# A change to a kernel

A Trainium2 kernel in raw Bass. Each change is traced through the code before it is run; then its result is given, and at the end why.

## The inputs

From the reference program:

~~~python
D_MODEL = 1024
BATCH = 1
SEQ = 1024
DEPTH = 1
DEC_BATCH = 8
DEC_SEQ = 1
PAST_LEN = 8192
PAGE_SIZE = 128
GDN_HEAD_DIM = 128
GDN_WIDTH = D_MODEL // 2
GDN_HEADS = GDN_WIDTH // GDN_HEAD_DIM
GDN_CHUNK = 64
CONV_WIDTH = 4
S5_CH_PER_GROUP = 16
S5_WIDTH = D_MODEL - GDN_WIDTH
S5_GROUPS = S5_WIDTH // S5_CH_PER_GROUP
S5_STATE = 64
MIX_WIDTH = GDN_WIDTH + S5_WIDTH
QKV_WIDTH = 3 * GDN_WIDTH
IN_COLS = QKV_WIDTH + GDN_WIDTH + 2 * GDN_HEADS + S5_WIDTH
N_EXPERTS = 16
N_EXPERT_GROUPS = 4
EXPERTS_PER_GROUP = N_EXPERTS // N_EXPERT_GROUPS
TOP_K = 2
D_EXPERT = 256
NORM_EPS = 1e-6
kernel_name = 'hymba_gdn_s5_grouped_moe_step'
~~~

The reference program's inputs, by name, type and shape:

~~~text
x_prompt: float32 [1, 1024, 1024]
x_sample: float32 [8, 1, 1024]
c_prompt: float32 [1, 1024]
c_sample: float32 [8, 1024]
state_conv: float32 [1, 8, 3, 1536]
state_gdn: float32 [1, 8, 4, 128, 128]
state_s5_re: float32 [1, 8, 32, 64]
state_s5_im: float32 [1, 8, 32, 64]
norm1_g: float32 [1, 1024]
norm2_g: float32 [1, 1024]
w_ada: float32 [1, 1024, 6144]
b_ada: float32 [1, 6144]
w_in: float32 [1, 1024, 2568]
conv_w: float32 [1, 4, 1536]
a_log: float32 [1, 4]
dt_bias: float32 [1, 4]
gdn_norm_g: float32 [1, 128]
s5_lambda_re: float32 [1, 32, 64]
s5_lambda_im: float32 [1, 32, 64]
s5_log_dt: float32 [1, 32]
s5_b_re: float32 [1, 32, 64, 16]
s5_b_im: float32 [1, 32, 64, 16]
s5_c_re: float32 [1, 32, 16, 64]
s5_c_im: float32 [1, 32, 16, 64]
s5_d: float32 [1, 512]
s5_glu_w: float32 [1, 512, 512]
s5_glu_b: float32 [1, 512]
s5_norm_g: float32 [1, 512]
w_out: float32 [1, 1024, 1024]
w_router: float32 [1024, 16]
b_router: float32 [16]
w_gate: float32 [1, 16, 1024, 256]
w_up: float32 [1, 16, 1024, 256]
w_down: float32 [1, 16, 256, 1024]
final_g: float32 [1024]
~~~

## The kernel

This version passes the check below. Parts that the changes do not touch are left out, as marked.

~~~python
from contextlib import ExitStack
import concourse.bass as bass
from concourse import mybir
ALU = mybir.AluOpType
ACT = mybir.ActivationFunctionType
AX = mybir.AxisListType
F32 = mybir.dt.float32
I32 = mybir.dt.int32
U32 = mybir.dt.uint32
P = 128
D = 1024
KD = D // P
SEQ = 1024
NT = SEQ // P
DEC = 8
T = SEQ + DEC
# ... lines 17 to 29 left out
SEG = T // 3
# ... lines 31 to 34 left out
    def did(self, ins, name=None):
        ins.then_inc(self.sem, 1)
        self.n += 1
        if name is not None:
            self.at[name] = self.n
    def wait(self, eng, name):
        eng.wait_ge(self.sem, self.at.get(name, 1))
    def drain(self, eng):
        if self.n:
            eng.wait_ge(self.sem, self.n)
def emit(nc, A, O, marks):
# ... lines 46 to 52 left out
    with ctx:
        sb = lambda name, shape, dt=F32: ctx.enter_context(nc.sbuf_tensor(name, shape, dt))
        ps = [ctx.enter_context(nc.psum_tensor(f"bank{i}", [P, 512], F32)) for i in range(8)]
        ident = sb("ident", [P, P])
        vecT = sb("vecT", [P, 117])
        modT = sb("modT", [P, 48, 9])
        hT = sb("hT", [P, KD, T])
        tail = sb("tail", [P, MQ, 3 + DEC])
        small = sb("small", [P, 64])
        cT = sb("cT", [P, KD, 9])
# ... lines 63 to 65 left out
        def room(flat):
            at = [0]
            def part(rows, *shape):
                size = 1
                for n in shape:
                    size *= n
                v = flat[0:rows, at[0]:at[0] + size]
                at[0] += size
                assert at[0] <= flat.shape[1]
                if len(shape) == 2:
                    v = v.rearrange("p (a b) -> p a b", b=shape[1])
                elif len(shape) == 3:
                    v = v.rearrange("p (a b c) -> p a b c", b=shape[1], c=shape[2])
                return v
            return part
# ... lines 81 to 103 left out
        qkvT = msb("qkvT", [P, MQ, T])
# ... lines 105 to 110 left out
        w_ring = s2.enter_context(nc.sbuf_tensor("w_ring", [P, 2, KD, 512], F32))
        w_gates = s2.enter_context(nc.sbuf_tensor("w_gates", [P, KD, 8], F32))
        pre = s2.enter_context(nc.sbuf_tensor("pre", [P, 2, 3 + T], F32))
# ... lines 114 to 124 left out
        gate_rows = scratch(8, T)
# ... lines 126 to 136 left out
        ada_row, cP = early(P, 2, 512), early(P, KD, 32)
        A1 = Q1.rearrange("p q n -> p (q n)")[:, 0:72].rearrange("p (k n) -> p k n", k=KD)
# ... lines 139 to 150 left out
        with nc.Block() as block:
            @block.sync
            def _(sp):
                def load_ada(h):
                    for k in range(KD):
# ... lines 156 to 195 left out
            def _(t):
# ... lines 197 to 199 left out
                for k in range(KD):
# ... lines 201 to 214 left out
                def ada(h):
# ... lines 216 to 220 left out
                    for k in range(KD):
                        if k % 2 == 0:
                            t.wait_ge(ada_land[h][k // 2], 32)
                        for n in range(2):
                            j = 32 * (2 * n + k % 2)
                            mm = t.matmul(ps[6][j:j + 32, :], cP[:, k, :], ada_in(h, k)[:, n, :], start=(k < 2), stop=(k >= KD - 2))
# ... lines 227 to 242 left out
                def qkv(m, s, ks):
                    q = m // 4
                    for k in ks:
                        mm = t.matmul(ps[3 * (m % 2) + s][:, 0:SEG], w_ring[:, q % 2, k, (m % 4) * P:(m % 4 + 1) * P],
                                      hT[:, k, s * SEG:(s + 1) * SEG], start=(k == 0), stop=(k == KD - 1))
                    return mm
                def modulated(h):
                    dve.wait(t, f"hT{h}")
                    act.wait(t, f"hT{h}")
                lo, hi = range(4), range(4, KD)
# ... lines 253 to 273 left out
                for m in range(2, MQ):
# ... lines 275 to 280 left out
                    for s in range(3):
                        mm = qkv(m, s, range(KD))
# ... lines 283 to 287 left out
                for x in range(3):
                    for k in range(KD):
                        mm = t.matmul(ps[x][0:8, 0:SEG], w_gates[:, k, :], hT[:, k, x * SEG:(x + 1) * SEG], start=(k == 0), stop=(k == KD - 1))
# ... lines 291 to 302 left out
                for step in range(2):
                    q = 3 + step
                    t.wait_ge(w_land[q % 2], 16 * (q // 2 + 1))
                    for i in range(9):
# ... lines 307 to 310 left out
                        for k in range(KD):
                            if i == NT:
                                tok = hT[:, k, SEQ:T]
                            elif step == 0:
                                tok = hT[:, k, i * P:(i + 1) * P]
                            else:
                                tok = hT[:, k, i:SEQ:LAGS]
                            mm = t.matmul(ps[b % 4][0:n, :], tok, w_ring[:, q % 2, k, :],
                                          start=(k == 0), stop=(k == KD - 1))
# ... lines 320 to 338 left out
            def _(a):
# ... lines 340 to 351 left out
                def root(part, name):
                    dve.wait(a, "ms" + name)
                    act.did(a.activation(small[:, part], small[:, part], ACT.Sqrt), "rms" + name)
                def evict(i):
                    n = P if i < NT else DEC
                    pe.wait(a, f"xT0_{i}")
                    act.did(a.activation(hT[:, 0:4, i * P:i * P + n], ps[i % 3][:, :].rearrange("p (k n) -> p k n", k=4)[:, :, 0:n], ACT.Copy), f"ev0_{i}")
# ... lines 359 to 368 left out
                for h in range(2):
# ... lines 370 to 374 left out
                    for k in (4 * h + 1, 4 * h + 3):
                        act.did(a.activation(hT[:, k, 0:SEQ], hT[:, k, 0:SEQ], ACT.Identity, scale=A1[:, k, 0:1], bias=modT[:, k, 0:1]), f"hT{h}")
                for m in range(MQ):
# ... lines 378 to 382 left out
                    for s in range(3):
                        act.did(a.activation(pre[:, m % 2, 3 + s * SEG:3 + (s + 1) * SEG],
                                             ps[3 * (m % 2) + s][:, 0:SEG], ACT.Copy), f"pre{m}")
# ... lines 386 to 392 left out
                for b in range(18):
# ... lines 394 to 400 left out
                    elif b == 3:
                        pe.wait(a, "Q")
                        act.did(a.activation(Q1[:, :, :].rearrange("p q n -> p (q n)"), ps[5][:, :], ACT.Copy))
                        act.did(a.activation(Q2[:, :, :].rearrange("p q n -> p (q n)"), ps[7][:, :], ACT.Copy), "Q")
                        pe.wait(a, "x0")
                        act.did(a.activation(X0[:, :, :].rearrange("p g (x b) -> p x b g", x=2),
                                             ps[4][:, 0:256].rearrange("p (x b g) -> p x b g", x=2, b=4), ACT.Copy), "X0")
# ... lines 408 to 411 left out
                    elif i < NT:
                        act.did(a.activation(V[:, :, i, :], ps[b % 4][:, :].rearrange("p (g c) -> p g c", c=CH), ACT.Copy), f"zu{b}")
                    else:
                        act.did(a.activation(Vd[:, :], ps[b % 4][0:n, :], ACT.Copy), f"zu{b}")
# ... lines 416 to 465 left out
            def _(v):
# ... lines 467 to 469 left out
                turned = ps[7][:, 0:72].rearrange("p (k n) -> p k n", k=KD)
# ... lines 471 to 482 left out
                def evict(i):
                    n = P if i < NT else DEC
                    pe.wait(v, f"xT1_{i}")
                    dve.did(v.tensor_copy(hT[:, 4:KD, i * P:i * P + n], ps[3 + i % 3][:, :].rearrange("p (k n) -> p k n", k=4)[:, :, 0:n]), f"ev1_{i}")
# ... lines 487 to 498 left out
                def modulation(h):
# ... lines 500 to 513 left out
                    for k in (4 * h, 4 * h + 2):
                        dve.did(v.tensor_scalar(hT[:, k, 0:SEQ], hT[:, k, 0:SEQ], A1[:, k, 0:1], modT[:, k, 0:1], ALU.mult, ALU.add))
                    dve.did(v.tensor_tensor(hT[:, ks, SEQ:T], hT[:, ks, SEQ:T], A1[:, ks, 1:9], ALU.mult))
                    dve.drain(v)
                    dve.did(v.tensor_tensor(hT[:, ks, SEQ:T], hT[:, ks, SEQ:T], modT[:, ks, 1:9], ALU.add), f"hT{h}")
# ... lines 519 to 524 left out
                for m in range(MQ):
                    act.wait(v, f"pre{m}")
                    w = [vecT[:, CONVW + i * MQ + m:CONVW + i * MQ + m + 1] for i in range(CW)]
                    y, yd = qkvT[:, m, 0:SEQ], qkvT[:, m, SEQ:T]
                    dve.did(v.tensor_copy(tail[:, m, :], pre[:, m % 2, SEQ:3 + T]))
                    dve.did(v.tensor_scalar(yd, convd[:, m, 0, :], w[0], None, ALU.mult))
                    dve.did(v.tensor_scalar(y, pre[:, m % 2, 0:SEQ], w[0], None, ALU.mult))
                    for i in range(1, CW):
                        dve.drain(v)
                        old = convd[:, m, i, :] if i < 3 else pre[:, m % 2, 3 + SEQ:3 + T]
# ... lines 535 to 630 left out
        sqT = t3("sqT", [P, T])
# ... lines 632 to 640 left out
        Y, vb, kTn, at, qg, kd = (hT[:, :, :].rearrange("p k t -> p (k t)")[:, n * 1024:(n + 1) * 1024]
# ... lines 642 to 646 left out
        SLOTS = 2 * T // P + EXPERTS
        REGION = -(-T // P)
        BLOCKS = EXPERTS * REGION + 4
        h2_d = dram("h2_d", (T, D))
# ... lines 651 to 657 left out
        with nc.Block() as block:
# ... lines 659 to 702 left out
            def _(t):
                for m in range(2 * HEADS):
                    (dve if m % 2 else act).wait(t, f"sq{m}")
                    for x in range(3):
                        mm = t.matmul(ps[2 + x][0:8, 0:SEG], pick[:, m, :], hT[:, m, x * SEG:(x + 1) * SEG], start=(m == 0), stop=(m == 2 * HEADS - 1))
# ... lines 708 to 837 left out
            def _(a):
                for m in range(0, 2 * HEADS, 2):
                    act.did(a.activation(hT[:, m, :], qkvT[:, m, :], ACT.Square), f"sq{m}")
# ... lines 841 to 851 left out
                for x in range(3):
                    act.did(a.activation(sqT[0:8, x * SEG:(x + 1) * SEG], ps[2 + x][0:8, 0:SEG], ACT.Copy), "ss_rows")
# ... lines 854 to 858 left out
                def scan_u(c):
                    if c >= 0:
                        for l in range(2):
                            pe.wait(a, f"u{c}_{l}")
                            act.did(a.activation(u[:, l].rearrange("p h n -> p (h n)"), ps[6 + l][:, 256:512], ACT.Copy), f"u{c}_{l}")
                def flat(x):
                    return x.rearrange("p h n -> p (h n)")
                for c in range(NT):
# ... lines 867 to 875 left out
                    for l in range(2):
                        pe.wait(a, f"kTn{c}_{l}")
                        act.did(a.activation(flat(kTn[:, b, l]), ps[3 * l + 2][:, 0:256], ACT.Copy), f"kTn{c}_{l}")
                    scan_u(c - 1)
                    for l in range(2):
                        pe.wait(a, f"N{c}_{l}")
                        act.did(a.activation(flat(N[:, l]), ps[3 * l + 2][:, 0:256], ACT.Copy), f"N{c}_{l}")
                    for l in range(2):
                        pe.wait(a, f"NL2_{c}_{l}")
                        act.did(a.activation(NL2[:, l].rearrange("p k h n -> p (k h n)"), ps[3 * l][:, :], ACT.Copy), f"NL2_{c}_{l}")
                    for l in range(2):
                        pe.wait(a, f"NL4_{c}_{l}")
                        act.did(a.activation(NL4[:, l].rearrange("p k h n -> p (k h n)"), ps[3 * l][:, :], ACT.Copy), f"NL4_{c}_{l}")
                    for l in range(2):
                        pe.wait(a, f"L8_{c}_{l}")
                        act.did(a.activation(flat(L8[:, l]), ps[3 * l][:, 0:256], ACT.Copy), f"L8_{c}_{l}")
                    for l in range(2):
                        pe.wait(a, f"X{c}_{l}")
                        act.did(a.activation(flat(Xi[:, l]), ps[3 * l + 1][:, 0:256], ACT.Copy), f"X{c}_{l}")
                    for k in range(1, 4):
                        for l in range(2):
                            pe.wait(a, f"Z{k}_{c}_{l}")
                            act.did(a.activation(flat(Zi[:, l]), ps[3 * l][:, 0:256], ACT.Copy), f"Z{k}_{c}_{l}")
                scan_u(NT - 1)
            @block.vector
            def _(v):
                v.wait_ge(hp_land, 32)
                dve.did(v.tensor_tensor(sp_t[:, 0], gates[:, :, 4:8], bc(hp[:, 0, :], [P, 9, HEADS], 1), ALU.add), "absx")
                for m in range(1, 2 * HEADS, 2):
                    dve.did(v.tensor_tensor(hT[:, m, :], qkvT[:, m, :], qkvT[:, m, :], ALU.mult), f"sq{m}")
# ... lines 906 to 998 left out
        hflat = hT[:, :, :].rearrange("p k t -> p (k t)")
# ... lines 1000 to 1010 left out
        with nc.Block() as block:
# ... lines 1012 to 1020 left out
            def _(g):
# ... lines 1022 to 1027 left out
                for h in range(HEADS):
                    for col, m in ((kcol, HEADS + h), (qcol, h)):
                        pool.did(g.tensor_tensor(col[:, h], bc(qkvT[:, m, SEQ:T], [P, DEC, DEC]), d8, ALU.mult), "cols")
            @block.scalar
            def _(a):
# ... lines 1033 to 1035 left out
                for i in range(9):
# ... lines 1037 to 1041 left out
                    act.did(a.activation(hT[:, 0:HEADS, i * P:i * P + n], ps[i % 4][:, :].rearrange("p (h n) -> p h n", h=HEADS)[:, :, 0:n],
                                         ACT.Copy, scale=vecT[:, GNG:GNG + 1]), f"oT{i}")
            @block.tensor
            def _(t):
# ... lines 1046 to 1053 left out
                for h in range(HEADS):
                    t.transpose(ps[0][0:DEC, h * P:(h + 1) * P], qkvT[:, 2 * HEADS + h, SEQ:T], ident[:, :])
                    mm = t.transpose(ps[1][0:DEC, h * P:(h + 1) * P], qkvT[:, HEADS + h, SEQ:T], ident[:, :])
# ... lines 1057 to 1152 left out
        y1T = t4("y1T", [P, 4, T])
# ... lines 1154 to 1175 left out
        ada_col = [y1T[:, :, :].rearrange("p k n -> p (k n)")[:, 0:KD * 512].rearrange("p (k n) -> p k n", k=KD),
                   hT[:, 4:8, :].rearrange("p k n -> p (k n)")[:, 0:KD * 512].rearrange("p (k n) -> p k n", k=KD)]
# ... lines 1178 to 1186 left out
        with nc.Block() as block:
# ... lines 1188 to 1209 left out
            def _(g):
# ... lines 1211 to 1233 left out
                for q in range(4):
                    gs, Es = slice(q * NG, (q + 1) * NG), Es2[:, q % 2]
                    for bnk in range(2):
                        dve.wait(g, f"rot{q}_{bnk}")
                        part = slice(4 * bnk, 4 * bnk + 4)
                        pool.did(g.tensor_tensor(zin[:, part], zin[:, part], z2[:, part], ALU.add), f"zin{q}_{bnk}")
# ... lines 1240 to 1247 left out
            def _(t):
                pool.wait(t, "clear")
                for q in range(4):
# ... lines 1251 to 1296 left out
                    for c in (2 * q, 2 * q + 1):
                        t.wait_ge(ada_col_land[c % 2], 16 * (q + 1))
                        for k in range(KD):
                            mm = t.matmul(ps[4 + c % 2][0:9, :], cT[:, k, :], ada_col[c % 2][:, k, :], start=(k == 0), stop=(k == KD - 1))
# ... lines 1301 to 1329 left out
            def _(a):
                for q in range(4):
# ... lines 1332 to 1334 left out
                    for bnk in range(2):
                        src = ps[bnk][:, :].rearrange("p (g n) -> p g n", g=4)
                        part = slice(4 * bnk, 4 * bnk + 4)
                        act.did(a.activation(BM[:, part, :], src, ACT.Copy))
                        act.did(a.activation(BS[:, part, 0:ST], src[:, :, ST:P], ACT.Copy))
                        act.did(a.activation(BS[:, part, ST:P], src[:, :, 0:ST], ACT.Copy, scale=-1.0), f"BM{q}")
# ... lines 1341 to 1343 left out
                    for bnk in range(2):
                        act.did(a.activation(U[:, 4 * bnk:4 * bnk + 4, :].rearrange("p g n -> p (g n)"), ps[2 + bnk][:, :], ACT.Copy))
                    act.did(a.activation(Ud[:, :, :, :].rearrange("p g v b -> p (g v b)"), ps[6][:, 0:2 * NG * DEC], ACT.Copy), f"U{q}")
                    pe.wait(a, f"x1_{q}")
                    act.did(a.activation(X1[:, :, q * NG:(q + 1) * NG].rearrange("p b g -> p g b"),
                                         ps[7][:, 0:NG * DEC].rearrange("p (g b) -> p g b", g=NG), ACT.Copy), f"x1_{q}")
                    pool.wait(a, f"zin{q}_1")
                    for c in range(2):
                        pe.wait(a, f"ada{2 * q + c}")
                        act.did(a.activation(ada_row[:, c * 512:(c + 1) * 512], ps[4 + c][0:9, :], ACT.Copy), f"ada_row{q}")
# ... lines 1354 to 1362 left out
                act.did(a.activation(prow[:, :], ps[0][0:GROUPS, 0:P], ACT.Copy))
                act.did(a.activation(xrow[:, :, :].rearrange("p x n -> p (x n)"), ps[1][:, 0:256], ACT.Copy), "states")
            @block.vector
            def _(v):
# ... lines 1367 to 1407 left out
                for q in range(4):
# ... lines 1409 to 1420 left out
                    for bnk in range(2):
                        part = slice(4 * bnk, 4 * bnk + 4)
                        src, turned = (ps[x + bnk][:, :].rearrange("p (g n) -> p g n", g=4) for x in (0, 2))
                        tt(zin[:, part], src, Ec[:, part, 1:NCH + 1], ALU.mult)
                        tt(z2[:, part], turned, Es[:, part, 1:NCH + 1], ALU.mult, f"rot{q}_{bnk}")
# ... lines 1426 to 1447 left out
        w_out = sb("w_out", [P, KD, D])
        w_r = sb("w_r", [P, KD, EXPERTS])
# ... lines 1450 to 1458 left out
        with nc.Block() as block:
            @block.sync
            def _(sp):
                sp.dma_start(glu_w[:, :, :], A["s5_glu_w"][0].rearrange("(k p) n -> p k n", p=P)).then_inc(g_land, 16)
                sp.dma_start(glu_b[:, :], A["s5_glu_b"][0:1, :].to_broadcast([P, GW])).then_inc(g_land, 16)
                sp.dma_start(w_out[:, :, :], A["w_out"][0].rearrange("(k p) n -> p k n", p=P)).then_inc(land6, 16)
# ... lines 1465 to 1495 left out
            def _(a):
                for i in range(9):
                    n = P if i < NT else DEC
                    pe.wait(a, f"y1T{i}")
                    act.did(a.activation(y1T[:, :, i * P:i * P + n], ps[i % 2][:, :].rearrange("p (k n) -> p k n", k=4)[:, :, 0:n], ACT.Copy), f"y1T{i}")
# ... lines 1501 to 1514 left out
            def _(v):
# ... lines 1516 to 1534 left out
                for i in range(9):
                    n = P if i < NT else DEC
                    pe.wait(v, f"oT{i}")
                    dst = hT[:, 4:8, i:SEQ:LAGS] if i < NT else hT[:, 4:8, SEQ:T]
                    dve.did(v.tensor_tensor(dst, ps[4 + i % 2][:, :].rearrange("p (k n) -> p k n", k=4)[:, :, 0:n],
                                            bc(vecT[:, SNG:SNG + 4], [P, 4, n]), ALU.mult), f"oT{i}")
        s5s.close()
        s6 = ctx.enter_context(ExitStack())
        t6 = lambda name, shape, dt=F32: s6.enter_context(nc.sbuf_tensor(name, shape, dt))
        H2 = t6("H2", [P, 9, D])
        rowsP = V[:, :, :, :].rearrange("p g k c -> p (g k c)")[:, 0:3 * D].rearrange("p (n d) -> p n d", n=3)
        rowsD = Yt[0:DEC, :, :].rearrange("p i n -> p (i n)")[:, 0:3 * D].rearrange("p (n d) -> p n d", n=3)
        r6 = room(small_room[:, :])
        A2 = r6(P, KD, 9)
        h2T = V[:, :, :, :].rearrange("p g k c -> p (g k c)")[:, 3 * D:4 * D].rearrange("p (k n) -> p k n", k=KD)
        EE = [P, 9, EXPERTS]
        wgu = w_out[:, :, :].rearrange("p k n -> p (k n)").rearrange("p (b k n) -> p b k n", b=2, k=KD)
        wdn = y1T[:, :, :].rearrange("p k n -> p (k n)")[:, 0:4 * D].rearrange("p (b k n) -> p b k n", b=2, k=2)
        wg_v = A["w_gate"][0].rearrange("e (k p) f -> e p k f", p=P)
        wu_v = A["w_up"][0].rearrange("e (k p) f -> e p k f", p=P)
        wd_v = A["w_down"][0].rearrange("e (k p) d -> e p k d", p=P)
        gu_in, dn_in = ([sem(f"{n}_even"), sem(f"{n}_odd")] for n in ("gate_up_land", "down_land"))
        def load_gate_up(sp, e, b):
            for dst, src in ((wgu[:, b, :, 0:FE], wg_v), (wgu[:, b, :, FE:2 * FE], wu_v)):
                sp.dma_start(dst, src[bass.ds(e, 1)].rearrange("o p k f -> (o p) k f")).then_inc(gu_in[b], 16)
        def load_down(sp, e, b):
            sp.dma_start(wdn[:, b], wd_v[bass.ds(e, 1)].rearrange("o p k d -> (o p) k d")).then_inc(dn_in[b], 16)
        ids, spot = r6(P, 9).bitcast(I32), r6(P, 9, 2).bitcast(U32)
        h2_out = sem("h2_out")
        lg, sel, oh1, oh2 = (r6(*EE) for _ in range(4))
        cnt, before = r6(*EE), r6(P, 10, EXPERTS)
        mk, tmp = r6(*EE), r6(*EE)
        ebase = r6(P, EXPERTS)
        pair = r6(P, 36, 3)
        pmax = r6(P, 36, 2)
        gsum, gtop = r6(P, 9, 4), r6(P, 9, 4)
        col = r6(P, 8, 9)
        rank_e = r6(P, 16)
        S2_ = SLOTS + 2
        sidx = r6(P, S2_, EXPERTS)
        cmp_ = r6(P, S2_, EXPERTS)
        ex = r6(P, 5, EXPERTS)
# ... lines 1577 to 1582 stand in the diff
        GT1, SH2, SC2, GT2 = 16, 24, 32, 40
        moe_room = room(H2[:, :, :].rearrange("p i d -> p (i d)"))
        xin = [moe_room(P, D) for p in range(2)]
        xT = [moe_room(P, KD, P) for p in range(2)]
        sg = [moe_room(P, FE) for p in range(2)]
        hh_ = [moe_room(P, FE) for p in range(2)]
        aT = [moe_room(P, 2, P) for p in range(2)]
        yo = [moe_room(P, D) for p in range(2)]
        who = [r6(P, 1).bitcast(I32) for p in range(2)]
        y_done = sem("y_done")
        who_in = [sem(f"who_in{p}") for p in range(2)]
        listed = sem("listed")
        x_in, y_out = ([sem(f"{n}{p}") for p in range(2)] for n in ("x_in", "y_out"))
        y_half, xT_half = sem("y_half"), sem("xT_half")
        xT_ps, xT_sb, gu_ps, silu_sb, h_sb, aT_ps, aT_sb, dn_ps, y_sb = (sem(n) for n in (
            "xT_ps", "xT_sb", "gu_ps", "silu_sb", "h_sb", "aT_ps", "aT_sb", "dn_ps", "y_sb"))
        ids_v, ys_v = (x.rearrange("(s p) d -> s p d", p=P) for x in (ids_d, ys_d))
        PAIRS = SLOTS // 2
        def pairs(eng, body, tail=None):
            used = eng.value_load(exp_t[0:1, EXPERTS:EXPERTS + 1], min_val=EXPERTS // 2, max_val=PAIRS)
            body(0)
            with eng.Fori(1, PAIRS) as it:
                with eng.If(it < used):
                    body(it)
            if tail is not None:
                tail(*(eng.value_load(exp_t[0:1, EXPERTS + n:EXPERTS + n + 1], min_val=n * EXPERTS // 2 - 1, max_val=n * PAIRS - 1) for n in (1, 2)))
        vrows = V[:, :, :, :].rearrange("p g k c -> p (g k c)")
        yn, gt2P, fg = vrows[:, 0:2 * D].rearrange("p (b d) -> p b d", b=2), vrows[:, 2 * D:3 * D], vrows[:, 3 * D:4 * D]
        gt2D = Yt[0:DEC, :, :].rearrange("p i n -> p (i n)")[:, 3 * D:4 * D]
        hflat2, wflat = (x[:, :, :].rearrange("p k t -> p (k t)") for x in (hT, w_out))
        sq8 = hflat2[:, 0:2 * D].rearrange("p (b d) -> p b d", b=2)
        sqj = hflat2[:, 2 * D:3 * D]
        diag = hflat2[:, 3 * D:3 * D + 512].rearrange("p (b j n) -> p b j n", b=2, j=2)
        YA = 6
        ya = [(wflat[:, 2 * n * D:2 * (n + 1) * D] if n < 4 else hflat2[:, 2 * (n - 2) * D:2 * (n - 1) * D]).rearrange("p (j d) -> p j d", j=2) for n in range(YA)]
        fland, ygot, y_fin = sem("fland"), [sem(f"ygot{n}") for n in range(YA)], [sem(f"y_fin{n}") for n in range(2)]
        fpe, fact, fdve = steps("s8_pe"), steps("s8_act"), steps("s8_dve")
        def moe_sync(sp):
# ... lines 1621 to 1655 left out
        def moe_tensor(t):
# ... lines 1657 to 1659 left out
            def transposes(it, p, s):
# ... lines 1661 to 1663 left out
                for k in range(KD):
# ... lines 1665 to 1684 left out
            def body(it):
                for p in range(2):
# ... lines 1687 to 1694 left out
                    for k in range(KD):
                        mm = t.matmul(ps[2 + p][:, :], xT[p][:, k, :], wgu[:, bass.ds(buf, 1), k, :].rearrange("p o n -> p (o n)"),
                                      start=(k == 0), stop=(k == KD - 1))
# ... lines 1698 to 1710 left out
        def moe_scalar(a):
            def out(it, p, s):
# ... lines 1713 to 1715 left out
                a.activation(yo[p][:, 0:512], ps[5][:, :], ACT.Copy).then_inc(y_half, 1)
                a.activation(yo[p][:, 512:D], ps[6][:, :], ACT.Copy).then_inc(y_sb, 1)
# ... lines 1718 to 1730 left out
            def tail(it, s):
                out(it, 1, s)
                for p in range(2):
                    a.wait_ge(y_out[p], it * 16 + 16)
                    a.activation(sg[p][:, 0:1], sg[p][:, 0:1], ACT.Copy).then_inc(silu_sb if p == 0 else y_done, 1)
# ... lines 1736 to 1772 left out
        def fin_gpsimd(g):
            dve.wait(g, "pos")
            g.wait_ge(y_done, 1)
            for i in range(9):
                n = P if i < NT else DEC
                if i >= YA:
                    fpe.wait(g, f"mix{i - YA}")
                for j in range(2):
                    g.indirect_dma_start(ya[i % YA][0:n, j, :], None, ys_d, bass.IndirectOffsetOnAxis(ap=pos[0:n, i, j:j + 1], axis=0)).then_inc(ygot[i % YA], 16)
        def fin_tensor(t):
            for i in range(9):
# ... lines 1784 to 1792 left out
                fpe.did(mm, f"mix{i}")
        def fin_scalar(a):
            dve.wait(a, "combine")
            def diagonals(i):
                if i >= 2:
                    fpe.wait(a, f"mix{i - 2}")
                for j in range(2):
                    fact.did(a.activation(diag[:, i % 2, j, :], ident[:, :], ACT.Copy, scale=combine[:, i, j:j + 1]), f"diag{i}")
# ... lines 1801 to 1809 left out
                        diagonals(i + 2)
                if 1 <= i < 10:
                    n = P if i - 1 < NT else DEC
                    fdve.wait(a, f"ms{i - 1}")
                    fact.did(a.activation(small[0:n, 9 + i:10 + i], small[0:n, 9 + i:10 + i], ACT.Sqrt), f"rms{i - 1}")
        def fin_vector(v):
            act.wait(v, "gt2")
            v.wait_ge(fland, 16)
            for i in range(11):
                if i < 9:
                    n = P if i < NT else DEC
                    gt = gt2P if i < NT else gt2D
                    mix = sq8[0:n, i % 2, :]
                    fpe.wait(v, f"mix{i}")
                    for half_ in range(2):
                        c = slice(half_ * 512, (half_ + 1) * 512)
                        fdve.did(v.tensor_tensor(mix[:, c], ps[4 + 2 * (i % 2) + half_][0:n, :], gt[0:n, c], ALU.mult), f"g{i}")
                    fdve.drain(v)
                    fdve.did(v.tensor_tensor(X2[0:n, i, :], X2[0:n, i, :], mix, ALU.add), f"x{i}")
                if 1 <= i < 10:
                    m = P if i - 1 < NT else DEC
                    fact.wait(v, f"ss{i - 1}")
                    fdve.did(v.tensor_scalar(small[0:m, 9 + i:10 + i], small[0:m, i - 1:i], 1.0 / D, EPS, ALU.mult, ALU.add), f"ms{i - 1}")
                if 2 <= i < 11:
                    m = P if i - 2 < NT else DEC
                    fact.wait(v, f"rms{i - 2}")
                    fdve.did(v.reciprocal(small[0:m, 18 + i:19 + i], small[0:m, 8 + i:9 + i]))
                    j = i - 2
                    if j >= 2:
                        v.wait_ge(y_fin[j % 2], 16 * (j // 2))
                    fdve.drain(v)
                    fdve.did(v.scalar_tensor_tensor(out=yn[0:m, j % 2, :], in0=X2[0:m, j, :], scalar=small[0:m, 20 + j:21 + j], in1=fg[0:m, :],
                                                   op0=ALU.mult, op1=ALU.mult), f"yn{j}")
        with nc.Block() as block:
            @block.sync
            def _(sp):
                for e in range(2):
                    load_down(sp, e, e)
# ... lines 1848 to 1854 stand in the diff
                    sp.dma_start(h2_d[i * P:i * P + n, :], H2[0:n, i, :]).then_inc(h2_out, 16)
                pe.wait(sp, "lg8")
                sp.dma_start(fg, A["final_g"].unsqueeze(0).to_broadcast([P, D])).then_inc(fland, 16)
                moe_sync(sp)
                fin_sync(sp)
            @block.gpsimd
            def _(g):
                pool.did(g.memset(upx[:, :], 1.0))
                pool.did(g.memset(ones_m[:, :], 1.0))
                pool.did(g.memset(lg[:, :, :], 0.5))
                pool.did(g.memset(valid[:, :], 0.0))
                pool.did(g.memset(before[:, 0, :], 0.0))
                pool.drain(g)
                pool.did(g.memset(valid[0:DEC, :], 1.0))
                for e in range(16):
# ... lines 1870 to 1875 stand in the diff
                pool.drain(g)
                pool.did(g.affine_select(out=upx[:, :], in_=upx[:, :], compare_op=ALU.is_gt, fill=0.0, base=0,
                                         pattern=[[1, P]], channel_multiplier=-1), "consts")
                g.wait_ge(ids_clear, 16)
                for r, tiles in enumerate(ROUTED):
                    dve.wait(g, f"pos{r}")
                    for i in tiles:
                        n = P if i < NT else DEC
                        for j in range(2):
                            g.indirect_dma_start(ids_d, bass.IndirectOffsetOnAxis(ap=spot[0:n, i, j:j + 1], axis=0), ids[0:n, i:i + 1], None).then_inc(scat, 16)
                moe_gpsimd(g)
                fin_gpsimd(g)
            def route_T(t, i):
                n = P if i < NT else DEC
                dve.wait(t, f"H2_{i}")
                if i >= 1:
                    act.wait(t, f"h2T{i - 1}")
                for k in range(KD):
                    mm = t.transpose(ps[4 + k // 4][:, (k % 4) * P:(k % 4) * P + n], H2[0:n, i, k * P:(k + 1) * P], ident[0:n, 0:n])
                pe.did(mm, f"h2T{i}")
            def route(t, i):
                n = P if i < NT else DEC
                act.wait(t, f"h2T{i}")
                if i >= 1:
                    act.wait(t, f"lg{i - 1}")
                for k in range(KD):
                    mm = t.matmul(ps[6][0:n, 0:EXPERTS], h2T[:, k, 0:n], w_r[:, k, :], start=(k == 0), stop=(k == KD - 1))
                pe.did(mm, f"lg{i}")
            def ranks(t, r):
                lo, hi = ROUTED[r][0], ROUTED[r][-1] + 1
                dve.wait(t, f"cnt{r}")
                if r > 0:
                    dve.wait(t, f"pos{r - 1}")
                t.matmul(ps[7][:, 0:(hi - lo) * EXPERTS], upx[:, :], cnt[:, lo:hi, :].rearrange("p i e -> p (i e)"), start=True, stop=False)
                pe.did(t.matmul(ps[7][:, 0:(hi - lo) * EXPERTS], ones_m[:, :], before[:, lo:hi, :].rearrange("p i e -> p (i e)"), start=False, stop=True), f"ranks{r}")
            @block.tensor
            def _(t):
                dve.wait(t, "A2")
                for n, base in enumerate((GT1, None, SH2)):
                    for half_ in range(2):
                        b = 2 * n + half_
                        for k in range(4 * half_, 4 * half_ + 4):
                            src = A2[:, k, :] if base is None else modT[:, base + k, :]
                            mm = t.matmul(ps[b % 4][:, (k % 4) * P:(k % 4 + 1) * P], src[:, 0:1].to_broadcast([P, P]), ident[:, :], start=True, stop=True)
                        for k in range(4 * half_, 4 * half_ + 4):
                            src = A2[:, k, :] if base is None else modT[:, base + k, :]
                            mm = t.matmul(ps[4 + b % 4][0:DEC, (k % 4) * P:(k % 4 + 1) * P], src[:, 1:9], ident[:, :], start=True, stop=True)
                        pe.did(mm, f"row{b}")
                        if b >= 3:
                            act.wait(t, f"row{b - 3}")
# ... lines 1926 to 1944 stand in the diff
                ranks(t, 2)
                route_T(t, 8)
                route(t, 8)
                for half_ in range(2):
                    for k in range(4):
                        mm = t.matmul(ps[half_][:, k * P:(k + 1) * P], modT[:, GT2 + 4 * half_ + k, 0:1].to_broadcast([P, P]), ident[:, :], start=True, stop=True)
                        mm = t.matmul(ps[2 + half_][0:DEC, k * P:(k + 1) * P], modT[:, GT2 + 4 * half_ + k, 1:9], ident[:, :], start=True, stop=True)
                pe.did(mm, "gt2")
                ranks(t, 3)
                dve.wait(t, "pos3")
                pe.did(t.matmul(ps[5][:, 0:EXPERTS], ones_m[:, :], before[:, 9, :], start=True, stop=True), "total")
                moe_tensor(t)
                fin_tensor(t)
            @block.scalar
            def _(a):
                for b in range(6):
                    n, half_ = b // 2, b % 2
                    pe.wait(a, f"row{b}")
                    act.did(a.activation(rowsP[:, n, half_ * 512:(half_ + 1) * 512], ps[b % 4][:, :], ACT.Copy))
                    act.did(a.activation(rowsD[:, n, half_ * 512:(half_ + 1) * 512], ps[4 + b % 4][0:DEC, :], ACT.Copy), f"row{b}")
                def route_copy(i):
                    n = P if i < NT else DEC
                    pe.wait(a, f"h2T{i}")
                    for half_ in range(2):
                        act.did(a.activation(h2T[:, 4 * half_:4 * half_ + 4, 0:n],
                                             ps[4 + half_][:, :].rearrange("p (k n) -> p k n", k=4)[:, :, 0:n], ACT.Copy), f"h2T{i}")
                def scores(i):
                    n = P if i < NT else DEC
                    pe.wait(a, f"lg{i}")
                    act.did(a.activation(lg[0:n, i, :], ps[6][0:n, 0:EXPERTS], ACT.Sigmoid), f"lg{i}")
# ... lines 1975 to 1983 stand in the diff
                    act.did(a.activation(small[0:n, 10 + i:11 + i], small[0:n, 10 + i:11 + i], ACT.Sqrt), f"rms{i}")
                for i in (7, 8):
                    route_copy(i)
                    scores(i)
                pe.wait(a, "gt2")
                for half_ in range(2):
                    c = slice(half_ * 512, (half_ + 1) * 512)
                    act.did(a.activation(gt2P[:, c], ps[half_][:, :], ACT.Copy))
                    act.did(a.activation(gt2D[:, c], ps[2 + half_][0:DEC, :], ACT.Copy), "gt2")
                moe_scalar(a)
                fin_scalar(a)
            @block.vector
            def _(v):
                def tt(out, x, y, op, name=None):
                    dve.drain(v)
                    dve.did(v.tensor_tensor(out, x, y, op), name)
                dve.did(v.tensor_scalar(A2[:, :, :], modT[:, SC2:SC2 + 8, :], 1.0, None, ALU.add))
                tt(A2[:, :, :], A2[:, :, :], bc(vecT[:, N2G:N2G + 8], [P, 8, 9]), ALU.mult, "A2")
                act.wait(v, "row5")
                v.wait_ge(land6, 48)
                pool.wait(v, "consts")
                dve.did(v.memset(ex[:, 3, :], 1.0))
                def choose(r):
                    lo, hi = ROUTED[r][0], ROUTED[r][-1] + 1
                    n, g = hi - lo, 4 * (hi - lo)
                    act.wait(v, f"lg{hi - 1}")
                    shape, one, two = [P, n, EXPERTS], oh1[:, lo:hi, :], oh2[:, lo:hi, :]
                    sl, m_ = sel[:, lo:hi, :], mk[:, lo:hi, :]
                    pr, pm = pair[:, 0:g, :], pmax[:, 0:g, :]
                    gs_, gt_ = gsum[:, 0:n, :], gtop[:, 0:n, :]
                    dve.did(v.tensor_tensor(sl, lg[:, lo:hi, :], bc(b_r[:, :], shape, 1), ALU.add))
                    x4 = sl.rearrange("p i (g a b) -> p (i g) a b", a=2, b=2)
                    dve.drain(v)
                    dve.did(v.tensor_tensor(pm, x4[:, :, :, 0], x4[:, :, :, 1], ALU.max))
                    dve.did(v.tensor_tensor(pr[:, :, 0:2], x4[:, :, :, 0], x4[:, :, :, 1], ALU.add))
                    tt(pr[:, :, 2], pm[:, :, 0], pm[:, :, 1], ALU.add)
                    dve.drain(v)
                    dve.did(v.tensor_reduce(gs_.rearrange("p i g -> p (i g)"), pr, AX.X, ALU.max))
# ... lines 2022 to 2030 left out
                    dve.did(v.tensor_scalar(gt_, gt_, 1e30, -1e30, ALU.mult, ALU.add))
                    tt(sl.rearrange("p i (g r) -> p (i g) r", r=4), sl.rearrange("p i (g r) -> p (i g) r", r=4),
                       gt_.rearrange("p i g -> p (i g)").unsqueeze(2).to_broadcast([P, g, 4]), ALU.add)
                    for oh in (one, two):
                        dve.drain(v)
                        dve.did(v.tensor_reduce(c1, sl, AX.X, ALU.max))
                        tt(m_, sl, bc(c1, shape), ALU.is_equal)
                        tt(m_, m_, bc(rank_e[:, :], shape, 1), ALU.mult)
                        dve.drain(v)
                        dve.did(v.tensor_reduce(c1, m_, AX.X, ALU.max))
                        tt(oh, m_, bc(c1, shape), ALU.is_equal)
                        if oh is one:
                            dve.drain(v)
                            dve.did(v.scalar_tensor_tensor(out=sl, in0=oh, scalar=-2e30, in1=sl, op0=ALU.mult, op1=ALU.add))
                    tt(cnt[:, lo:hi, :], one, two, ALU.add)
                    if hi == 9:
                        dve.drain(v)
                        dve.did(v.tensor_scalar(cnt[:, NT, :], cnt[:, NT, :], valid[:, :], None, ALU.mult))
                    for i in range(lo, hi):
                        tt(before[:, i + 1, :], before[:, i, :], cnt[:, i, :], ALU.add, f"cnt{r}")
                def place(r):
                    lo, hi = ROUTED[r][0], ROUTED[r][-1] + 1
                    n = hi - lo
                    shape, m_, t_ = [P, n, EXPERTS], mk[:, lo:hi, :], tmp[:, lo:hi, :]
                    pe.wait(v, f"ranks{r}")
                    dve.did(v.tensor_tensor(t_, ps[7][:, 0:n * EXPERTS].rearrange("p (i e) -> p i e", e=EXPERTS), bc(ebase[:, :], shape, 1), ALU.add))
                    for j, oh in enumerate((oh1, oh2)):
                        tt(m_, oh[:, lo:hi, :], t_, ALU.mult)
                        dve.drain(v)
                        dve.did(v.tensor_reduce(col[:, 5 + j, lo:hi], m_, AX.X, ALU.add))
                    dve.drain(v)
                    dve.did(v.tensor_copy(spot[:, lo:hi, :], col[:, 5:7, lo:hi].rearrange("p n i -> p i n")), f"pos{r}")
                for i in range(9):
                    n = P if i < NT else DEC
                    row = rowsP if i < NT else rowsD
                    for half_ in range(2):
                        b, c0 = 2 * (i % 2) + half_, half_ * 512
                        if half_ == 1 and i in (4, 7, 8):
                            choose((4, 7, 8).index(i))
# ... lines 2070 to 2075 stand in the diff
                    dve.did(v.tensor_scalar(small[0:n, 10 + i:11 + i], small[0:n, i:i + 1], 1.0 / D, EPS, ALU.mult, ALU.add), f"ms{i}")
                    act.wait(v, f"rms{i}")
                    dve.did(v.reciprocal(small[0:n, 20 + i:21 + i], small[0:n, 10 + i:11 + i]))
                    dve.drain(v)
                    dve.did(v.scalar_tensor_tensor(out=H2[0:n, i, :], in0=X2[0:n, i, :], scalar=small[0:n, 20 + i:21 + i], in1=row[0:n, 1, :],
                                                   op0=ALU.mult, op1=ALU.mult))
                    tt(H2[0:n, i, :], H2[0:n, i, :], row[0:n, 2, :], ALU.add, f"H2_{i}")
                place(2)
                choose(3)
                place(3)
                b4 = lambda c: c.unsqueeze(2).to_broadcast(EE)
                pe.wait(v, "total")
                dve.did(v.tensor_copy(ex[:, 0, :], ps[5][:, 0:EXPERTS]))
                dve.drain(v)
                dve.did(v.tensor_scalar(ex[:, 0, :], ex[:, 0, :], 1.0 / P, 127.0 / P - 127.0 / 256, ALU.mult, ALU.add))
                dve.drain(v)
                dve.did(v.tensor_scalar(ex[:, 0, :], ex[:, 0, :], ROUND, -ROUND, ALU.add, ALU.add))
                dve.drain(v)
                dve.did(v.tensor_scalar(ex[:, 0, :], ex[:, 0, :], 1.0, None, ALU.max))
                dve.drain(v)
                dve.did(v.tensor_tensor_scan(ex[:, 1, :], ex[:, 3, :], ex[:, 0, :], 0.0, ALU.mult, ALU.add))
                tt(ex[:, 2, :], ex[:, 1, :], ex[:, 0, :], ALU.subtract)
                dve.drain(v)
                dve.did(v.tensor_copy(exp_t[:, 0:EXPERTS], ex[0:1, 2, :]))
                dve.drain(v)
                dve.did(v.tensor_scalar(ex[:, 4, :], ex[:, 0, :], -1.0, float(REGION), ALU.mult, ALU.add))
                dve.did(v.scalar_tensor_tensor(out=ex[:, 2, :], in0=ex[:, 2, :], scalar=float(P), in1=ebase[:, :], op0=ALU.mult, op1=ALU.subtract))
                tt(cmp_[:, :, :], bc(ex[:, 1, :], [P, S2_, EXPERTS], 1), sidx[:, :, :], ALU.is_le)
                dve.drain(v)
                dve.did(v.tensor_reduce(sidx[:, :, 2], cmp_[:, :, :], AX.X, ALU.add))
                tt(cmp_[:, :, :], cmp_[:, :, :], bc(ex[:, 4, :], [P, S2_, EXPERTS], 1), ALU.mult)
                dve.drain(v)
                dve.did(v.tensor_reduce(sidx[:, :, 1], cmp_[:, :, :], AX.X, ALU.add))
                tt(sidx[0:1, :, 1:2], sidx[0:1, :, 1:2], sidx[0:1, :, 0:1], ALU.add)
                dve.drain(v)
                dve.did(v.tensor_scalar(slot_t[:, :, 3:4], sidx[0:1, :, 1:2], float(BLOCKS - 1), None, ALU.min))
                dve.did(v.tensor_copy(sidx[:, :, 0], sidx[:, :, 2]))
                dve.drain(v)
                dve.did(v.tensor_scalar(sidx[:, :, 0], sidx[:, :, 0], float(EXPERTS - 1), None, ALU.min))
# ... lines 2115 to 2159 left out
_INS = ["x_prompt", "x_sample", "c_prompt", "c_sample", "state_conv", "state_gdn", "state_s5_re", "state_s5_im",
        "norm1_g", "norm2_g", "w_ada", "b_ada", "w_in", "conv_w", "a_log", "dt_bias", "gdn_norm_g",
        "s5_lambda_re", "s5_lambda_im", "s5_log_dt", "s5_b_re", "s5_b_im", "s5_c_re", "s5_c_im", "s5_d",
        "s5_glu_w", "s5_glu_b", "s5_norm_g", "w_out", "w_router", "b_router", "w_gate", "w_up", "w_down", "final_g"]
# ... lines 2164 to 2168 left out
    for _ in range(2):
# ... lines 2170 to 2183 left out
~~~

## The check

Each version is built for the chip and then run in the instruction-level simulator with its race detector on. The run must end, and the outputs must be finite and agree with the reference within bounds. A version can fail by a data race, a semaphore race, a deadlock, NaN or inf, wrong values, a read of memory that it has not written, or a refusal by the build. The simulator fills memory that was never written with NaN and refuses most reads of bytes that still belong to an earlier tile.

## Change 1, to the kernel above

~~~diff
--- before.py
+++ after.py
@@ -1577,6 +1577,7 @@
         valid = r6(P, 1)
         upx = r6(P, P)
         ones_m = r6(P, P)
+        pick_d = r6(P, DEC)
         ROUTED = ((0, 1, 2), (3, 4, 5), (6,), (7, 8))
         scat = sem("scat")
         pe, act, dve, pool = steps("s6_pe"), steps("s6_act"), steps("s6_dve"), steps("s6_pool")
@@ -1848,7 +1849,7 @@
                 for i in range(9):
                     n = P if i < NT else DEC
                     if i == NT:
-                        pe.wait(sp, "mix8_1")
+                        pe.wait(sp, "part1")
                         for e in range(2):
                             load_gate_up(sp, e, e)
                     dve.wait(sp, f"H2_{i}")
@@ -1870,6 +1871,11 @@
                     pool.did(g.memset(rank_e[:, e:e + 1], float(16 - e)))
                 pool.did(g.iota(sidx[:, :, :], pattern=[[1, S2_], [0, EXPERTS]], base=0, channel_multiplier=0,
                                 allow_small_or_imprecise_dtypes=True))
+                pool.did(g.tensor_tensor(pick_d, ident[:, 24:32], ident[:, 56:64], ALU.add))
+                pool.drain(g)
+                pool.did(g.tensor_tensor(pick_d, pick_d, ident[:, 88:96], ALU.add))
+                pool.drain(g)
+                pool.did(g.tensor_tensor(pick_d, pick_d, ident[:, 120:128], ALU.add), "pick_d")
                 pool.did(g.iota(ids, pattern=[[P, 9]], base=0, channel_multiplier=1))
                 pool.did(g.iota(ebase[:, :], pattern=[[REGION * P, EXPERTS]], base=0, channel_multiplier=0,
                                 allow_small_or_imprecise_dtypes=True))
@@ -1926,19 +1932,36 @@
                 act.wait(t, "row5")
                 t.wait_ge(land6, 48)
                 t.wait_ge(rland, 32)
+                def decode_sum(half_):
+                    pool.wait(t, "pick_d")
+                    act.wait(t, f"part{half_}")
+                    dve.wait(t, f"mix7_{half_}")
+                    pe.did(t.matmul(ps[2 + half_][0:DEC, :], pick_d, H2[:, NT, half_ * 512:(half_ + 1) * 512], start=True, stop=True), f"mix{NT}_{half_}")
                 for i in range(9):
                     n = P if i < NT else DEC
                     for half_ in range(2):
                         b = 2 * (i % 2) + half_
                         if i >= 2:
                             dve.wait(t, f"mix{i - 2}_{half_}")
+                        if i == NT:
+                            for k in range(KD):
+                                j = 32 * (k % 4)
+                                mm = t.matmul(ps[b][j:j + 32, :], hT[:, k, T - 32:T], w_out[:, k, half_ * 512:(half_ + 1) * 512], start=(k < 4), stop=(k >= 4))
+                            pe.did(mm, f"part{half_}")
+                            if half_ == 0:
+                                route(t, i - 2)
+                            continue
                         for k in range(KD):
                             mm = t.matmul(ps[b][0:n, :], hT[:, k, i * P:i * P + n], w_out[:, k, half_ * 512:(half_ + 1) * 512], start=(k == 0), stop=(k == KD - 1))
                         pe.did(mm, f"mix{i}_{half_}")
                         if half_ == 0 and i >= 2:
                             route(t, i - 2)
-                            if i in (5, 8):
-                                ranks(t, (i - 5) // 3)
+                            if i == 5:
+                                ranks(t, 0)
+                    if i == NT:
+                        decode_sum(0)
+                        ranks(t, 1)
+                        decode_sum(1)
                     if i >= 1:
                         route_T(t, i - 1)
                 route(t, 7)
@@ -1975,9 +1998,16 @@
                 pool.wait(a, "consts")
                 for i in range(9):
                     n = P if i < NT else DEC
+                    def part(half_):
+                        pe.wait(a, f"part{half_}")
+                        act.did(a.activation(H2[:, NT, half_ * 512:(half_ + 1) * 512], ps[half_][:, :], ACT.Copy), f"part{half_}")
+                    if i == NT:
+                        part(0)
                     if i >= 2:
                         route_copy(i - 2)
                         scores(i - 2)
+                    if i == NT:
+                        part(1)
                     dve.wait(a, f"x1_{i}")
                     act.did(a.activation(H2[0:n, i, :], X2[0:n, i, :], ACT.Square, accum_out=small[0:n, i:i + 1]), f"ss{i}")
                     dve.wait(a, f"ms{i}")
@@ -2070,6 +2100,8 @@
                         if half_ == 1 and i in (5, 8):
                             place((i - 5) // 3)
                         pe.wait(v, f"mix{i}_{half_}")
+                        if i == NT:
+                            b = 2 + half_
                         dve.did(v.tensor_tensor(H2[0:n, i, c0:c0 + 512], ps[b][0:n, :], row[0:n, 0, c0:c0 + 512], ALU.mult), f"mix{i}_{half_}")
                     tt(X2[0:n, i, :], X2[0:n, i, :], H2[0:n, i, :], ALU.add, f"x1_{i}")
                     act.wait(v, f"ss{i}")
~~~

### Trace

1. Hunks in order.
- Room: `pick_d = r6(P, DEC)` takes 8 more floats per partition from `small_room`.
- Sync: the gate before `load_gate_up` moves from pe `mix8_1` to pe `part1`.
- GpSimd: three adds build `pick_d` from `ident` columns 24:32, 56:64, 88:96, 120:128.
- PE: at i=8, 32-column matmuls go to `ps[0]`/`ps[1]` by quadrant; `decode_sum` writes `ps[2]`/`ps[3]` rows 0:8; `ranks(t, 1)` moves between the two sums.
- ACT: `part(0)`, `part(1)` copy `ps[0]`/`ps[1]` into `H2[:, 8, :]`.
- DVE: at i=8 the source bank becomes `2 + half_`.

2. Does `pick_d` fit? Eight floats are 32 bytes per partition. The size of `small_room` is on a line left out, so the total cannot be formed. `who` is allocated after it and shifts by 8 without changing alignment to 4 bytes. `r6(P, DEC)` has one free shape, so it returns a plain [128, 8] slice usable as an operand.

3. Are the pool adds legal and ordered? Each reads two SBUF fp32 operands from partition 0; no PSUM is involved. Add 1 writes `pick_d`; `pool.drain(g)` waits for the full count; add 2 updates in place; another drain; add 3 carries the name "pick_d". Even the cross-core rule for Pool instructions is met, and each core touches only its own partitions anyway. `ident` comes from an earlier block and nothing printed here rewrites it. Result: `pick_d[p, m]` is 1 for p in {24+m, 56+m, 88+m, 120+m}, else 0; all 128 rows are written.

4. What do the partial matmuls compute? T = 1032, so `hT[:, k, T - 32:T]` is columns 1000..1031; decode tokens are 1024..1031, at stationary columns 24..31. For k=0, j=0; k=3, j=96; k=4, j=0 again; k=7, j=96. `start=(k < 4)` opens each quadrant once, `stop=(k >= 4)` closes it. Quadrant q holds terms k=q and k=q+4; decode row m sits at 32q+24+m, which is exactly what `pick_d` selects. The sum over q gives all eight k. The other 24 rows are finite prompt tokens multiplied by 0. The columns 1000..1023 are real data: the previous block fills `hT[:, 4:8, i:SEQ:LAGS]` for all i, and the first four k planes come from the `oT` copies.

5. Four accumulation groups are open in one bank; does one `start` clear another? The Trainium skill's PSUM page says a first matmul clears the bank only on the quadrants written. Here M = 32 fills precisely one quadrant, so the groups are independent. Contraction is 128 rows, so these are column tiles, not different row tiles; column tiles may share a bank on disjoint partitions. `ada` uses the same 32-row placement.

6. Is one increment on the k=7 matmul enough for `part0`? The TensorE page of the Trainium skill states that matmuls complete in program order, so the last covers the other quadrants. ACT then reads all 128 rows of `ps[0]`, all written.

7. Are the banks free? `ps[0]` last held mix6_0, and `dve.wait(t, f"mix{i - 2}_{half_}")` with i=8 still precedes the branch; the same holds for `ps[1]`. `decode_sum(h)` writes `ps[2+h]`, last holding mix7_h; `dve.wait(t, f"mix7_{half_}")` covers its reader. Later the gt2 matmuls write `ps[0..3]`. By then PE has passed `act.wait part0/part1`, and `route_T(t, 8)` waits for dve `H2_8`, which follows DVE's two reads of `ps[2]`, `ps[3]`. No bank is shared by two engines at once.

8. `H2[:, 8, :]` as staging. ACT writes half 0 on 128 partitions, PE reads it after `act.wait part0`, DVE overwrites rows 0:8 after `pe.wait mix8_0`. Half 1 is the same with part1/mix8_1. DVE writing columns 0:512 while ACT writes 512:1024 touches different bytes. ACT's Square into `H2[0:8, 8, :]` waits for `x1_8`, after DVE's add has read both halves. No printed access to `H2[:, 8]` in this block precedes `part(0)`. The MoE tiles over `H2` start after routing; their first waits are on lines left out, but the decode matmul's readings end before `mix8_1`, hence before `H2_8`, which the `h2_d` store needs.

9. Could the four queues lock? ACT, i=7: route_copy(5), scores(5), ss7, rms7. Then `part(0)` needs pe part0. PE reaches part0 after route_T(6), which needs `H2_6` and `h2T5`; both precede it on their engines. After part0, PE runs `route(6)`, needing act `h2T6`; ACT does route_copy(6) straight after `part(0)`, and h2T6 on PE is already issued. scores(6) needs lg6, given by that route. `part(1)` needs part1, which PE issues next with only mix6_1 to wait for. Then decode_sum(0): act part0 and dve mix7_0 are met. DVE at i=7 half 1 runs `choose(1)`, needing lg5 from ACT i=7: available before ACT i=8.

10. Continue with `ranks(t, 1)`: cnt1 from that choose, pos0 from place(0) at i=5, which needs ranks0, still issued at PE i=5. DVE, i=8: half 0 needs mix8_0, posted without any DVE step of i=8. Half 1: choose(2) needs lg6, place(1) needs ranks1, both independent of mix8_1. Then mix8_1 needs part1 and mix7_1. Then `x1_8` frees ACT. `ranks(t, 2)` waits cnt2 and pos1, both of which DVE reaches. No cycle appears. First trips, i=0 and 1, are unchanged.

11. Does the earlier gate on sync expose `w_out`? `load_gate_up` overwrites `wgu`, an alias of `w_out`. Its last readers are the half-1 part matmuls; `decode_sum` reads `pick_d` and `H2` only. Part1 completing means every earlier matmul is complete. The gate suffices.

12. Names: pe `part0`, `part1`, act `part0`, `part1` are each recorded once on separate step counters; `mix8_h` is recorded by `decode_sum`. `self.at.get(name, 1)` would give 1 for a name not yet traced; the printed `for _ in range(2)` is followed by left-out lines, yet sync already waits on PE names traced later, such as "lg8". Each step counter is incremented only by the compute instructions of one engine, so no wait on it can be met by a different increment.

13. Operands of `decode_sum`: lhsT [128, 8], moving [128, 512] fp32, output one full bank width on rows 0:8, with `start=True`. DVE reads `ps[2 + half_][0:8]` and `rowsD` from partition 0: one PSUM input. Rounding changes only by fp32 association.

14. Weighing: no fault is found on the printed lines. The riskiest new access is DVE's overwrite of the staged `H2[0:8, 8, :]`, closed by `pe.wait(v, f"mix{i}_{half_}")`, since that name now belongs to the selecting matmul. The residue of doubt is the unseen size of `small_room`. The forecast is a pass.

Verdict before the run: it passes the check (chance of passing: 88 in 100).

### Result

The version passed the check. It also gave the right result on a Trainium2 chip.

## Why change 1 passed

A near version deadlocked:

~~~text
DeadlockException: Deadlock detected!
simulate(): machine quiescent with 29 timeline(s) still parked — deadlock:
  core 0 I-6495: parked on SemWait { wait: SyncWait { sync_type: semaphore, id: 160, ant_name: Some("s6_pe"), wait_mode: sem_ge_imm, wait_value: Some(40), wait_reg: None }, receive_overhead_ns: 0 }
  core 0 I-6638: parked on SemWait { wait: SyncWait { sync_type: semaphore, id: 162, ant_name: Some("s6_dve"), wait_mode: sem_ge_imm, wait_value: Some(151), wait_reg: None }, receive_overhead_ns: 8 }
[cut]
~~~

From that version to this one:

~~~diff
--- before.py
+++ after.py
@@ -1951,5 +1951,4 @@
                             if half_ == 0:
                                 route(t, i - 2)
-                                ranks(t, 1)
                             continue
                         for k in range(KD):
@@ -1961,6 +1960,7 @@
                                 ranks(t, 0)
                     if i == NT:
-                        for half_ in range(2):
-                            decode_sum(half_)
+                        decode_sum(0)
+                        ranks(t, 1)
+                        decode_sum(1)
                     if i >= 1:
                         route_T(t, i - 1)
@@ -1999,11 +1999,14 @@
                 for i in range(9):
                     n = P if i < NT else DEC
+                    def part(half_):
+                        pe.wait(a, f"part{half_}")
+                        act.did(a.activation(H2[:, NT, half_ * 512:(half_ + 1) * 512], ps[half_][:, :], ACT.Copy), f"part{half_}")
                     if i == NT:
-                        for half_ in range(2):
-                            pe.wait(a, f"part{half_}")
-                            act.did(a.activation(H2[:, NT, half_ * 512:(half_ + 1) * 512], ps[half_][:, :], ACT.Copy), f"part{half_}")
+                        part(0)
                     if i >= 2:
                         route_copy(i - 2)
                         scores(i - 2)
+                    if i == NT:
+                        part(1)
                     dve.wait(a, f"x1_{i}")
                     act.did(a.activation(H2[0:n, i, :], X2[0:n, i, :], ACT.Square, accum_out=small[0:n, i:i + 1]), f"ss{i}")
~~~

The easiest place to break is the order between PE and ACT at i=8. PE issues the half-0 partial products, then `route(t, i - 2)`, which does `act.wait(t, f"h2T{i}")` for tile 6, and only then the half-1 products that post `part1`. ACT must therefore run `route_copy(6)` before it waits for `part1`. The line that keeps this is `if i == NT: part(1)`, placed after `scores(i - 2)`, with only `part(0)` before `route_copy`.

In the near version ACT looped over both halves first. ACT waited for `part1` while PE waited for `h2T6`, which ACT posts later: a cycle. The rule comes from the code: each queue is traced in order and waits on counts.

The message fits. Counting `s6_pe` by hand: 6 for the rows, 36 at `h2T6`, 37 at `part0`, 38 at `lg6`, 39 at `ranks1` (still in half 0 there), 40 at `part1`. The parked wait is for 40. The waiter is likely ACT or sync, since both wait for `part1`. The `s6_dve` wait for 151 is likely a consequence; `choose` is partly left out, so it cannot be counted. Moving `ranks(t, 1)` out of half 0 was not needed to break this cycle: `cnt1` and `pos0` need neither `part1` nor `h2T6` (not run).

The trace in hindsight. The forecast was right. Step 9 decided it: "ACT does route_copy(6) straight after `part(0)`", with `part(1)` after `scores(6)`, is exactly the order whose loss deadlocked the near version. Step 14 names another access, the overwrite of the staged `H2`, as riskiest; the near run points to the ACT order instead. Step 2 left the size of `small_room` open, step 8 the first waits of the MoE tiles, and step 12 the second tracing pass. The result settles the space, since the build succeeded, and shows no failure from the other two; the chip run gave the right result as well.

To carry over. When a change splits one result into halves that one engine copies while the producing engine waits between the halves for that copier's other work, write both queues' orders side by side and check that the copier posts the awaited name before it waits for the second half.
